# A change to a kernel

A Trainium2 kernel in Tile. Each change is traced through the code before it is run; then its result is given, and at the end why.

## The inputs

From the reference program:

~~~python
D_MODEL = 1024
BATCH = 1
SEQ = 512
DEPTH = 1
CHUNK = 64
QBLK = 128
N_MIXERS = 4
N_MEM = 256
ATT_HEADS = 16
ATT_HD = D_MODEL // ATT_HEADS
ML_HEADS = 4
ML_DK = D_MODEL // 2 // ML_HEADS
ML_DV = D_MODEL // ML_HEADS
GLA_HEADS = 4
GLA_DK = D_MODEL // 2 // GLA_HEADS
GLA_DV = D_MODEL // GLA_HEADS
GLA_RANK = 16
GLA_TAU = 16.0
XA_HEADS = 4
XA_HD = D_MODEL // XA_HEADS
D_FF = 2816
CONV_W = 3
DN_ALPHA = (2.0 * DEPTH) ** 0.25
DN_BETA = (8.0 * DEPTH) ** -0.25
LN_EPS = 1e-5
RMS_EPS = 1e-6
FOX_F_BIAS = 2.0
ML_F_BIAS = 3.0
SB_IN = 3 * D_MODEL
FOX_IN = 3 * D_MODEL + ATT_HEADS
ML_WIDTHS = [ML_HEADS * ML_DK, ML_HEADS * ML_DK, ML_HEADS * ML_DV, ML_HEADS * ML_DV, ML_HEADS, ML_HEADS]
GLA_WIDTHS = [GLA_HEADS * GLA_DK, GLA_HEADS * GLA_DK, GLA_HEADS * GLA_DV, GLA_HEADS * GLA_DV, GLA_RANK]
F32 = jnp.float32
HEAD_A = 64
N_HEADS_A = 8
C_A = N_HEADS_A * HEAD_A
R_DECAY = 64
R_ICLR = 64
R_VRES = 32
GN_EPS = HEAD_A * 1e-5
C_B = 512
C_C = 512
N_POOL_GROUPS = 4
def setup_inputs(seed=0):
    out = dict(first_inputs(seed))
    for name, value in second_inputs(seed + 1).items():
        if name != "x":
            out[name + "_2"] = value
    return out
def setup_inputs(seed=0):
    import zlib
    import numpy as np
    out = dict(_drawn_inputs(seed))
    spreads = {}
    factors = {'ffn_conv_b': 4.148,
     'rwkv_w_up_2': 28.766,
     'rwkv_a0_2': 4.333,
     'rwkv_k_k_2': 13.595,
     'rwkv_gn_b_2': 7.606,
     'rwkv_k_a_2': 2.693}
    for name, (base, spread) in spreads.items():
        noise = np.random.default_rng([zlib.crc32(name.encode()), seed]).standard_normal(out[name].shape)
        drawn = base * np.exp(spread * noise) if base else spread * noise
        out[name] = __import__('jax').numpy.asarray(drawn.astype(out[name].dtype))
    for name, factor in factors.items():
        out[name] = (out[name] * factor).astype(out[name].dtype)
    return out
~~~

## The kernel

This version passes the check below. Parts that the changes do not touch are left out, as marked.

~~~python
import math
import functools
from contextlib import ExitStack
import concourse.bass as bass
import concourse.tile as tile
from concourse import mybir
from concourse._compat import with_exitstack
from concourse.masks import make_identity
F32 = mybir.dt.float32
F32R = mybir.dt.float32r
I32 = mybir.dt.int32
AF = mybir.ActivationFunctionType
ALU = mybir.AluOpType
PSUM = bass.MemoryType.PSUM
P = 128
S = 512
D = 1024
KC = D // P
# ... lines 19 to 24 stand in the diff
ALPHA = 2.0 ** 0.25
LN_EPS = 1e-5
RMS_EPS = 1e-6
MAGIC = 0x5F3759DF
COLS = {}
_at = 0
for _n, _w in (("ffw0", 2 * NF), ("ffw1", 2 * NF), ("ffw2", 2 * NF), ("ffb", 2 * NF), ("mu", 17), ("w0", 4), ("a0", 4),
               ("k_k", 4), ("k_a", 4), ("r_k", 4), ("gn_w", 4), ("gn_b", 4), ("cw0", 4), ("cw1", 4), ("cw2", 4),
               ("pool_scale", 4), ("inv", 16)):
    COLS[_n] = _at
    _at += _w
C0 = float(math.exp(-0.5))
GN_EPS = 64e-5
def f32(ap):
    return ap.bitcast(F32)
class Split:
    def __init__(self, hi, lo):
# ... lines 42 to 50 stand in the diff
def model_kernel(ctx: ExitStack, tc: tile.TileContext, a: dict, out: bass.AP, dbg: dict):
    nc = tc.nc
    stop = dbg.get("stop")
    V, G, A, T = nc.vector, nc.gpsimd, nc.scalar, nc.tensor
    ctx.enter_context(tc.manual_schedule())
    const = ctx.enter_context(tc.tile_pool(name="const", bufs=1))
    wp = ctx.enter_context(tc.tile_pool(name="wp", bufs=1))
    big = ctx.enter_context(tc.tile_pool(name="big", bufs=1))
    sm = ctx.enter_context(tc.tile_pool(name="sm", bufs=1))
    psp = ctx.enter_context(tc.tile_pool(name="psp", bufs=1, space=PSUM))
    ALLS = slice(None)
# ... lines 62 to 68 stand in the diff
        return big.tile(shape, dt, tag="B", bufs=5, name=name)
    def big_split(name, shape):
        return Split(bigt(name + "h", shape), bigt(name + "l", shape))
    def sub(s, *idx):
        return Split(s.hi[idx], s.lo[idx])
    units = []
    spare_units = set()
    loaded, conved, taken, ringed, freed = [0], [0], [0], [0], [0]
# ... lines 77 to 80 left out
    def w_load():
        i = loaded[0]
        if i >= len(units) or i >= conved[0] + RAW * len(raw_of):
            return False
        raws[i] = raw_of[i % len(raw_of)]()
        u = units[i]
        nc.sync.dma_start(raws[i] if len(u.shape) == 2 else raws[i].rearrange("p (k m) -> p k m", m=M), u)
        loaded[0] += 1
        return True
    def w_conv():
# ... lines 91 to 106 left out
        A.copy(w.hi, raw)
        lo_of.tensor_tensor(w.lo, raw, f32(w.hi), ALU.subtract)
# ... lines 109 to 111 left out
    def w_take():
        i = taken[0]
        taken[0] += 1
        while i not in ready:
# ... lines 116 to 130 left out
    wait = dict(WAIT, **dbg.get("wait", {}))
# ... lines 132 to 148 left out
    def beside(gen, wait=0):
        back.append([gen, wait])
# ... lines 151 to 164 left out
        T.matmul(ps, l, r, start=start, stop=stop)
# ... lines 166 to 170 left out
    def mm3(ps, pairs, start=True, stop=True, ticks=True):
# ... lines 172 to 181 left out
    def split_to(x, hi, lo, eng=G):
# ... lines 183 to 185 left out
    def gemm_T(ps, w, x, t0=0, t1=S):
        wv = view(w, KC, P)
        mm3(ps, [(sub(wv, ALLS, k), sub(x, ALLS, k, slice(t0, t1))) for k in range(KC)])
    def chunk(x, n=S, tag="g"):
        ps = bank(tag, "ps_chunk")
# ... lines 191 to 193 left out
    def chunks_by_halves(tags, x):
        pss = [bank(t, "ps_lead") for t in tags]
        ws = [w_take() for _ in tags]
        for ps, w in zip(pss, ws):
# ... lines 198 to 204 left out
    def rsqrt(v, eps, fill=()):
        fill = list(fill)
        n = v.shape[1]
        new = lambda name: sm.tile([P, n], F32, tag=f"rs{n}", bufs=12, name=name)
        ve, nv, y, t = new("rs_v"), new("rs_n"), new("rs_y"), new("rs_t")
        V.tensor_scalar(ve, v, eps, None, ALU.add)
        V.tensor_scalar(nv, v, eps, -0.5, ALU.add, ALU.mult)
        V.tensor_scalar(y.bitcast(I32), ve.bitcast(I32), -0.5, float(MAGIC), ALU.mult, ALU.add)
        for _ in range(3):
            if n == 1:
                V.scalar_tensor_tensor(t, y, nv, y, ALU.mult, ALU.mult)
            else:
                V.tensor_tensor(t, y, y, ALU.mult)
                V.tensor_tensor(t, t, nv, ALU.mult)
            if fill:
                fill.pop(0)()
            V.scalar_tensor_tensor(y, t, 1.5, y, ALU.add, ALU.mult)
            if fill:
                fill.pop(0)()
        while fill:
            fill.pop(0)()
        return y
# ... lines 227 to 236 left out
    def rows_units(name, *steps):
        for n, cs in steps:
            for c in cs:
                if n:
                    spare_units.add(len(units))
                units.append(a[name][n, c])
    MEM_AT = 6
    for hp in range(NPAIR):
        if hp == MEM_AT:
            for u in range(2):
                spare_units.add(len(units))
                units.append(a["memT"][4 * u:4 * u + 4].rearrange("k p m -> p k m"))
        qk = [a["w_qk"][hp], a["w_qk"][NPAIR + hp]]
        v = lambda g: [a["w_v"][g, 0], a["w_v"][g, 1]]
        units += qk + v(0) if hp == 0 else qk + v((hp + 1) // 2) if hp % 2 and hp < 7 else qk
    units += [a["w_xk"][c] for c in range(8)]
    rows_units("w_o", (0, range(4)), (1, range(4)))
    units += [a["w_xv"][n, c] for n in range(2) for c in range(4)]
    units += [a["w_xq"][c] for c in range(8)]
    rows_units("w_xo", (0, range(3)), (1, range(3)), (0, [3]), (1, [3]))
    for f0, f1 in parts:
        for c in range(f0, f1):
            if c == KEEP_AT:
                rows_units("w_dn", (1, range(f0 // 2, f1 // 2)))
            units += [a["w_ff"][j] for j in (c, NF + c)]
        if f1 == NF:
            rows_units("w_dn", (0, range(f0 // 2, f1 // 2)))
        else:
            units += [a["w_dn"][n, c] for n in range(2) for c in range(f0 // 2, f1 // 2)]
    units += [a["w_in"][16]]
    units += [a["w_in"][4 * n + p] for p in (0, 1) for n in range(3)]
    units += [a["w_in"][c + i] for i in range(4) for c in (21, 25, 17, 29)]
    merge_units = lambda n: [u for d in range(0, 8, 2)
                             for u in (a["w_in"][41 + 8 * n + d], a["w_br"][n, d // 2], a["w_in"][42 + 8 * n + d])]
    units += merge_units(1)
    units += [a["w_in"][4 * n + p] for p in (2, 3) for n in range(3)]
    units += [a["w_in"][c + i] for i in POOLS for c in (33, 37)]
    units += [a["w_in"][12 + p] for p in range(4)]
    units += merge_units(2)
    units += [a["w_in"][41 + d] for d in range(KC)] + [a["w_br"][0, d] for d in range(4)]
    rows_units("w_out", (1, range(4)), (0, range(4)))
    xT = big_split("xT", [P, KC, S])
    yT = big_split("yT", [P, NPAIR, S])
    x_raw = {}
    at_ctx = ExitStack()
    at = at_ctx.enter_context(tc.tile_pool(name="at", bufs=1))
    def att(tag, bufs, name, shape=None, dt=F32):
        return at.tile(shape or [P, S], dt, tag=tag, bufs=bufs, name=name)
    def load_x(k):
        x_raw[k] = att("w", 5, "xr")
        nc.sync.dma_start(x_raw[k], a["xT"][k])
    def conv_x(k):
        xr = x_raw.pop(k)
        A.copy(xT.hi[:, k], xr)
        V.tensor_tensor(xT.lo[:, k], xr, f32(xT.hi[:, k]), ALU.subtract)
    om = const.tile([P, 17], F32, name="om")
# ... lines 293 to 299 stand in the diff
        V.tensor_scalar(oka, col("k_a", 0, 4), -1.0, 1.0, ALU.mult, ALU.add)
        nc.sync.dma_start(wup[0:64], a["w_up"])
        nc.sync.dma_start(wup[64:128], a["a_up"])
        G.memset(bd1, 0.0)
# ... lines 304 to 315 stand in the diff
    def first_load(c, o):
        nc.sync.dma_start(raw2[c][:, o], units[c][:, o])
    def first_conv(c, o):
        A.copy(first[c].hi[:, o], raw2[c][:, o])
        V.tensor_tensor(first[c].lo[:, o], raw2[c][:, o], f32(first[c].hi[:, o]), ALU.subtract)
    FIRST = [(0, slice(0, 256)), 0, (1, slice(0, 256)), 1, (0, slice(256, 1024)), 2, (1, slice(256, 1024)), 3, 4, 5, 6, 7]
    order = [f for f in FIRST if f not in (5, 6, 7)]
# ... lines 323 to 333 left out
    ready.update(enumerate(first))
    colp = const.tile([P, a["cols"].shape[1]], F32, name="colp")
    nc.sync.dma_start(colp, a["cols"])
    ident = const.tile([P, P], F32, name="ident")
    make_identity(nc, ident)
    masks = at.tile([P, 3, S], F32, name="masks")
    G.memset(masks, 0.0)
    for m, o in [(0, 0), (0, 384), (1, 384), (2, 128), (2, 384)]:
        G.affine_select(out=masks[:, m, o:o + P], in_=masks[:, m, o:o + P], pattern=[[-1, P]],
                        compare_op=ALU.is_gt, fill=1.0, base=0, channel_multiplier=1)
    def qk_tile(name):
        return att("qk", 7, name, dt=F32R)
    k_lo = [at.tile([P, S], F32R, name=f"kl{e}") for e in range(2)]
    for e in range(2):
        A.mul(k_lo[e][hrow(1 - e)], masks[hrow(1 - e), 0], 0.0)
    def gemm_q(ps=None):
        if ps is None:
            ps = chunk(xT)
        q = [qk_tile("q") for _ in range(2)]
        for e in range(2):
            A.copy(q[e][hrow(e)], ps[hrow(e)])
        for e in range(2):
            own = hrow(e)
            V.tensor_tensor(q[e][hrow(1 - e)], ps[own], f32(q[e][own]), ALU.subtract)
        return q
    def gemm_k(ps=None):
# ... lines 360 to 362 left out
        for o in range(2):
            for e in range(2):
                A.copy(k[e].hi[hrow((e + o) % 2)], ps[hrow(e)])
        for e in range(2):
            own = hrow(e)
            V.tensor_tensor(k[e].lo[own], ps[own], f32(k[e].hi[own]), ALU.subtract)
        return k
    vws = []
    def gemm_v(vs, t):
        if not vws:
            vws.extend(view(w_take(), 4, 256) for _ in range(2))
        ps = bank("g", "ps_v", [P, 2, 2, HD])
        mm3(ps.rearrange("p a b d -> p (a b d)"),
            [(sub(xT, ALLS, k, tok(t)), sub(vws[k // 4], ALLS, k % 4)) for k in range(KC)])
        if t == NT - 1:
# ... lines 378 to 383 left out
    def attention(hp, q, k, vs):
# ... lines 385 to 389 left out
        def weights_of(pss, m):
            keep = att("keep", 2, "keep")
# ... lines 392 to 409 left out
        pss = [bank("a", "ps_s") for _ in range(2)]
# ... lines 411 to 414 left out
        yield wait["at0"]
        for e in range(2):
# ... lines 417 to 421 left out
            yield wait["at0"]
# ... lines 423 to 425 left out
            yield wait["at1"] if e == 0 else wait["at2"]
# ... lines 427 to 440 left out
        yield wait["at3"]
        group([(0, 2, 2), (0, 3, 2), (1, 2, 2), (1, 3, 2)])
        yield wait["at3"]
# ... lines 444 to 446 left out
        yield wait["at4"]
# ... lines 448 to 456 left out
    for hp in range(NPAIR):
# ... lines 458 to 466 left out
        else:
            pss = [bank("g", "ps_chunk") for _ in range(2)]
# ... lines 469 to 482 left out
        beside(attention(hp, q, k, vs[hp // 2]), wait["as"] if hp < NPAIR - 1 else wait["as7"])
# ... lines 484 to 491 left out
        ps = chunk(memT, M)
# ... lines 493 to 512 left out
    def add_residual(ps, t, n, scale=ALPHA):
# ... lines 514 to 517 left out
    def moments(t):
        mv = sm.tile([P, 2], F32, tag="mv", bufs=4, name="mv")
        V.bn_aggr(mv, stats[t])
        return mv
    def layer_norm(pool, t, g, b):
        mv = moments(t)
# ... lines 524 to 528 left out
        for n in range(2):
            cs = slice(512 * n, 512 * n + 512)
            V.scalar_tensor_tensor(half(t, n), tmp[:, cs], rs, b[:, cs], ALU.mult, ALU.add)
    def to_T(src, hT, t, c, diag=None):
        ps = bank("b", "ps_hT", [P, 4, P])
# ... lines 534 to 543 left out
    def gemm_rows(x, finish, room, plan=PLAN, kept=()):
# ... lines 545 to 550 left out
        pss = {}
# ... lines 552 to 588 left out
    def four(name, shape, dt=F32):
        return xa.tile(shape, dt, tag="four", bufs=2, name=name)
# ... lines 591 to 593 left out
    def finish_norm(pool, gb, hT):
        def finish(t, n, ps):
            add_residual(ps, t, n)
            row_stats(t, n)
            if n == 1:
                layer_norm(pool, t, *gb)
                beside(turn(hres[:, t], hT, t), wait["turn"])
        return finish
    def eight(name, shape):
        return xa.tile(shape, F32R, tag="eight", bufs=2, name=name)
# ... lines 604 to 608 left out
    for n in range(2):
        ws = [view(w_take(), 2, 512) for _ in range(4)]
        pss = [bank(t, "ps_v2") for t in ("gg", "gc")[n]]
# ... lines 612 to 625 left out
    def memory_head(h):
        pT = Split(four("pTh", [P, 2, S], F32R), four("pTl", [P, 2, S], F32R))
        prs = []
        for t0 in (0, 2):
# ... lines 630 to 633 left out
            mx, nm, sums, ri = (sm.tile([P, 2], F32, tag=n, bufs=4, name=n) for n in ("mx", "nm", "sums", "ri"))
# ... lines 635 to 671 left out
        ps = chunk(hT)
# ... lines 673 to 702 left out
    dram = ctx.enter_context(tc.tile_pool(name="dram", bufs=1, space=bass.MemoryType.DRAM))
    x2 = dram.tile([NT, P, D], F32, name="x2")
# ... lines 705 to 714 left out
        A.activation(c, ps, AF.Identity, scale=cw(2), bias=col("ffb", j))
# ... lines 716 to 718 left out
    def gated(f, cg, cv):
# ... lines 720 to 722 left out
        yield wait["gl" if end else "gate"]
# ... lines 724 to 732 left out
    for pi, (f0, f1) in enumerate(parts):
        if pi:
            run_ahead(spare_in(bigt("wxh", [P, 8, 512]), bigt("wxl", [P, 8, 512])))
        for f in range(f0, f1):
            if f == KEEP_AT:
                kept = kept_units()
            cs = []
            for isv in range(2):
                ps = lead.pop(0)() if lead else chunk(hT)
                cs.append(conv(f + NF * isv, ps))
            beside(gated(f, *cs))
# ... lines 744 to 747 left out
        def finish_down(t, n, ps):
            add_residual(ps, t, n, None if last else ALPHA)
            if last:
                row_stats(t, n)
                if n == 1:
                    layer_norm(ff, t, ln_g, ln_b)
                    if stop != "x2":
                        beside(second_in(t, *second_norm(t)), wait[f"sn{t}"])
        def second_norm(t):
            nc.sync.dma_start(x2[t], hres[:, t])
            ms = sm.tile([P, 2], F32, tag="ms2", bufs=4, name="ms")
            hp = ff.tile([P, D], F32, tag="hp", bufs=2, name="hp")
            for n in range(2):
                cs = slice(512 * n, 512 * n + 512)
                sq = ff.tile([P, 512], F32, tag="sq", bufs=2, name="sq")
                A.activation(sq, half(t, n), AF.Square, accum_out=ms[:, n:n + 1])
                G.tensor_tensor(hp[:, cs], half(t, n), pre[:, cs], ALU.mult)
            return ms, hp
        def second_in(t, ms, hp):
            ms2 = sm.tile([P, 1], F32, tag="ms", bufs=4, name="ms2")
            V.tensor_scalar(ms2, ms[:, 0:1], ms[:, 1:2], 1.0 / D, ALU.add, ALU.mult)
            nx = rsqrt(ms2, RMS_EPS)
            diag = None
            if t < NT - 1:
                A.mul(hp, hp, nx)
            else:
                diag = ff.tile([P, P], F32, tag="diag", bufs=1, name="diag")
                V.tensor_scalar(diag, ident, nx, None, ALU.mult)
            yield wait[f"st{t}"]
            yield from turn(hp, h3T, t, diag)
# ... lines 778 to 780 left out
        else:
            for n in range(2):
                pss = [bank(t, "ps_d") for t in ("aabb" if n == 0 else "gggc")]
                for f in range(f0, f1):
                    if (f - f0) % 2 == 0:
                        w = view(w_take(), 2, 512)
                    for t in range(NT):
                        mm3(pss[t], [(sub(gated_of(f), ALLS, tok(t)), sub(w, ALLS, (f - f0) % 2))], start=f == f0, stop=f == f1 - 1)
                    if (f - f0) % 2:
                        w_done()
                for t in range(NT):
                    finish_down(t, n, pss[t])
    if stop == "x2":
        dump([hres[:, t] for t in range(NT)])
        ff_ctx.close()
        return
    until(lambda: {0, 1} <= turned)
    hT = h3T()
    lead = chunks_by_halves("ggga", hT)
    until(lambda: len(turned) == NT)
    drain()
# ... lines 802 to 817 stand in the diff
        ps = proj_in()
        s = make(name)
        A.activation(s, ps, AF.Identity, scale=om[:, j:j + 1])
        V.scalar_tensor_tensor(s[:, 1:S], ps[:, 0:S - 1], col("mu", j), s[:, 1:S], ALU.mult, ALU.add)
        return s
    def silu(x, name, ps=False, make=temp):
        sg = make(name + "_s")
        A.activation(sg, x, AF.Sigmoid)
        (V if ps else G).tensor_tensor(sg, x, sg, ALU.mult)
        return sg
    NB2 = 2
# ... lines 829 to 844 stand in the diff
        for z, (o, b) in enumerate(((sg, "w0"), (ai, "a0"))):
            ps = bank("b", "ps_wa")
            T.matmul(ps, wup[hrow(z), tok(p)], wa[hrow(z)], start=True, stop=True)
            A.activation(o, ps, AF.Sigmoid, bias=col(b, p))
        sq = slot("sq")
        A.activation(sq, k, AF.Square, scale=col("k_k", p))
        cs = slot("cs")
        V.tensor_tensor_scan(cs, reset.rearrange("p c t -> p (c t)"), sg, 0.0, ALU.mult, ALU.add)
        yield wait["p1"]
        ps = bank("b", "ps_ss")
        for t in range(NT):
            T.matmul(ps[:, 2 * t:2 * t + 2], sq[:, tok(t)], bd1[:, :, 0], start=True, stop=True)
        ss = sm.tile([P, 8], F32, tag="ss", bufs=2, name="ss")
        V.tensor_scalar(ss, ps[:, 0:8], 1e-24, None, ALU.max)
        ri = rsqrt(ss, 0.0)
        rb = slot("rb", [P, 8, HD])
        A.copy(rb, ri.unsqueeze(2).to_broadcast([P, 8, HD]))
# ... lines 862 to 870 stand in the diff
        ps = bank("b", "ps_ri")
        for t in range(NT):
            T.transpose(ps[:, tok(t)], rb[:, 2 * t:2 * t + 2].rearrange("p a b -> p (a b)"), ident)
        kk = slot("kk")
        V.scalar_tensor_tensor(kk, k, col("k_k", p), ps, ALU.mult, ALU.mult)
# ... lines 876 to 884 stand in the diff
            T.matmul(ps, bd1r.rearrange("p a b -> p (a b)"), part, start=part is rk.hi, stop=part is rk.lo)
# ... lines 886 to 899 stand in the diff
            for t in range(NT):
# ... lines 901 to 943 stand in the diff
        G.memset(xt.rearrange("p j i -> p (j i)")[:, 0::33], 1.0)
        yield
        lo_ring[0] = G
        for j in range(31):
            n = 31 - j
            tm = b2.tile([64, 256], F32, tag="tm", bufs=1, name="tm")[:, 0:(j + 1) * n].rearrange("p (c i) -> p c i", i=n)
            V.tensor_tensor(tm, ab[:, j:j + 1, j + 1:32].to_broadcast([64, j + 1, n]),
                            xt[:, 0:j + 1, j:j + 1].to_broadcast([64, j + 1, n]), ALU.mult)
            V.tensor_tensor(xt[:, 0:j + 1, j + 1:32], xt[:, 0:j + 1, j + 1:32], tm, ALU.add)
# ... lines 953 to 1058 stand in the diff
        if b:
            yield from together(*[rwkv_out(p) for p in pairs])
    def new_y(name):
        ysplit.clear()
        ycur["t"] = bigt(name, [P, 2, 4, S])
    def y_split(i, x):
        yield wait["ysp"]
        split_to(x, ycur["t"][:, 0, i], ycur["t"][:, 1, i])
        ysplit.add(i)
    def rwkv_out(p):
        o = temp("yo")
        V.scalar_tensor_tensor(o, bvs[p], col("gn_b", p), zss.pop(p), ALU.add, ALU.mult)
        yield wait["yo"]
        ya[p] = split_to(o, slot("yah", dt=F32R), slot("yal", dt=F32R))
    def short_conv(i):
        ps = proj_in()
        cu = temp("cu")
        A.copy(cu, ps)
        ps = proj_in()
        V.tensor_tensor(cu, ps, cu, ALU.mult)
        y = temp("cy")
        A.activation(y, cu, AF.Identity, scale=col("cw2", i))
        for r in (1, 0):
            V.scalar_tensor_tensor(y[:, 2 - r:S], cu[:, 0:S - 2 + r], col(f"cw{r}", i), y[:, 2 - r:S], ALU.mult, ALU.add)
        ps = proj_in()
        V.tensor_tensor(y, ps, y, ALU.mult)
        zs = silu(proj_in(), "cz", ps=True)
        G.tensor_tensor(y, y, zs, ALU.mult)
        beside(y_split(i, y), 1)
    def pool(i, pw):
        x = temp("pu")
        A.copy(x, proj_in())
        pooled = {}
        beside(pool_window(i, x, pooled))
        zs = silu(proj_in(), "pz", ps=True)
        beside(pool_mix(i, pw, pooled, zs), wait["mix"])
    def pool_window(i, x, pooled):
# ... lines 1096 to 1098 left out
        while w < win:
            s2 = temp("ps2")
            G.tensor_tensor(s2[:, w:S], s[:, w:S], s[:, 0:S - w], ALU.add)
            G.tensor_copy(s2[:, 0:w], s[:, 0:w])
            s, w = s2, 2 * w
        yield wait[f"pw{i}"]
        V.scalar_tensor_tensor(s[:, win - 1:S], s[:, win - 1:S], 1.0 / win, x[:, win - 1:S], ALU.mult, ALU.subtract)
        V.tensor_tensor(s[:, 0:win - 1], s[:, 0:win - 1], col("inv", 0, win - 1), ALU.mult)
        V.tensor_tensor(s[:, 0:win - 1], s[:, 0:win - 1], x[:, 0:win - 1], ALU.subtract)
        pooled["h"] = split_to(s, temp("plh", dt=F32R), temp("pll", dt=F32R))
    def pool_mix(i, pw, pooled, zs):
        while not pooled:
            yield
        yield wait["mx"]
        ps = bank("b", "ps_mix")
        mm3(ps, [(sub(pw, ALLS, i), pooled["h"])], ticks=False)
        V.scalar_tensor_tensor(zs, ps, col("pool_scale", i), zs, ALU.mult, ALU.mult)
        yield from y_split(i, zs)
    def gate(g):
        A.activation(g, proj_in(), AF.Sigmoid)
        return g
    def merge(n):
        if "t" not in mT:
            mT["t"] = bigt("merged", [P, KC, S], F32)
        merged = mT["t"]
        y = [sub(Split(ycur["t"][:, 0], ycur["t"][:, 1]), ALLS, i) for i in range(4)] if n else ya
        for d in range(KC):
            g = gate(temp("gate")) if n else gates[:, d]
            if d % 2 == 0:
                w = w_take()
            wv = Split(*[x.rearrange("p (c k n) -> p c k n", c=2, k=4) for x in (w.hi, w.lo)])
            if n:
                until(lambda: len(ysplit) == 4)
            ps = bank("g", "ps_br")
            mm3(ps, [(sub(wv, ALLS, d % 2, k), y[k]) for k in range(4)])
            if d % 2:
                w_done()
            if n == 1:
                V.tensor_tensor(merged[:, d], ps, g, ALU.mult)
            else:
                V.tensor_tensor(g, ps, g, ALU.mult)
                G.tensor_tensor(merged[:, d], merged[:, d], g, ALU.add)
            if n == 0 and d > 1:
                fin(d - 2)
        if n == 0:
            fin(KC - 2)
            fin(KC - 1)
    mT = {}
    ya = [None] * 4
    ps = proj_in()
    A.activation(wa, ps, AF.Identity, scale=om[:, 16:17])
    V.scalar_tensor_tensor(wa[:, 1:S], ps[:, 0:S - 1], col("mu", 16), wa[:, 1:S], ALU.mult, ALU.add)
    A.activation(wa[0:64], wa[0:64], AF.Tanh)
    def rwkv_all():
        for b in range(2):
            yield from rwkv_steps(b)
    def rwkv_in(b):
        for p in (2 * b, 2 * b + 1):
            rkv[p] = tuple(shifted(4 * n + p, "rkv"[n], slot) for n in range(3))
    beside(rwkv_all())
    rwkv_in(0)
    new_y("yb")
    for i in range(4):
        short_conv(i)
    merge(1)
    rwkv_in(1)
    pw_raw = temp("pw_raw", [P, 4, P])
    nc.sync.dma_start(pw_raw, a["pool_w"].rearrange("g c d -> c g d"))
    pw = quad("pw", [P, 2, 4, P], F32R)
    pw = split_to(pw_raw, pw[:, 0], pw[:, 1])
    new_y("yp")
    for i in POOLS:
        pool(i, pw)
    for p in range(4):
        z = shifted(12 + p, "z", temp)
        zss[p] = silu(z, "z", make=slot)
        if p < 2:
            until(lambda: p in normed)
            beside(rwkv_out(p), 2)
    merge(2)
    gates = bigt("gates", [P, KC, S], F32)
    for d in range(KC):
        gate(gates[:, d])
    drain()
    if stop == "ya":
        for p in range(4):
            t = slot("dbg")
            V.tensor_tensor(t, f32(ya[p].hi), f32(ya[p].lo), ALU.add)
            nc.sync.dma_start(out[p], t)
        return
    mg = {}
    def fin(d):
        m = mT["t"][:, d]
        mg[d] = Split(mgh[:, d], slot("mgl", dt=F32R))
        A.copy(mg[d].hi, m)
        V.tensor_tensor(mg[d].lo, m, f32(mg[d].hi), ALU.subtract)
    post = quad("post", [P, D])
    nc.sync.dma_start(post, a["post_w"][0].partition_broadcast(P))
    run_ahead(spare_in(bigt("wxh", [P, 8, 512]), bigt("wxl", [P, 8, 512])))
    raw_of.append(lambda: quad("wr", [P, 1024]))
    mgh = bigt("mgh", [P, KC, S])
    merge(0)
    xr, oh = {}, {}
    def load_xr():
        for t in range(NT):
            xr[t] = [slot("xr") for _ in range(2)]
            for z in range(2):
                nc.sync.dma_start(xr[t][z], x2[t][:, 512 * z:512 * z + 512])
    def finish_out(t, n, ps):
        cs = slice(512 * n, 512 * n + 512)
        if n == 0:
            stats[t] = sm.tile([P, 2, 6], F32, tag="bn", bufs=4, name="bn")
        V.bn_stats(stats[t][:, n], ps)
        if n == 1:
            mv = moments(t)
            ms = sm.tile([P, 1], F32, tag="ms", bufs=4, name="ms")
            V.scalar_tensor_tensor(ms, mv[:, 0:1], mv[:, 0:1], mv[:, 1:2], ALU.mult, ALU.add)
        o = oh[t, n] = temp("oh")
        def scaled(z):
            z = slice(z, z + 512 // (1 + n))
            V.tensor_tensor(o[:, z], ps[:, z], post[:, cs][:, z], ALU.mult)
        if n == 0:
            scaled(0)
            return
        rs = rsqrt(ms, RMS_EPS, [functools.partial(scaled, z) for z in (0, 256)])
        for z in (1, 0):
            cs = slice(512 * z, 512 * z + 512)
            V.scalar_tensor_tensor(xr[t][z], oh[t, z], rs, xr[t][z], ALU.mult, ALU.add)
            nc.sync.dma_start(out[0, tok(t), cs], xr[t][z])
    gemm_rows(lambda k: mg[k], finish_out, (),
              PLAN2[:2] + [load_xr] + PLAN2[2:], kept_units())
def pack(inputs):
# ... lines 1231 to 1233 left out
    def cols(w):
        k, n = w.shape
        return w.reshape(k // P, P, n // P, P).transpose(2, 1, 0, 3).reshape(n // P, P, k)
    def rows(w, n, kc):
        k, m = w.shape
        return w.reshape(k // (P * kc), kc, P, m // n, n).transpose(3, 0, 2, 1, 4).reshape(m // n, k // (P * kc), P, kc * n)
    def tok(x):
        return x.T.reshape(x.shape[1] // P, P, x.shape[0])
    x, mem = i["x"][0], i["mem"][0]
    r["xT"] = tok(x)
# ... lines 1244 to 1260 left out
    inv = np.broadcast_to((1.0 / np.arange(1, 17)).astype(np.float32), (P, 16))
# ... lines 1262 to 1287 left out
~~~

## The check

Each version is built for the chip and then run in the instruction-level simulator with its race detector on. The run must end, and the outputs must be finite and agree with the reference within bounds. A version can fail by a data race, a semaphore race, a deadlock, NaN or inf, wrong values, a read of memory that it has not written, or a refusal by the build. The simulator fills memory that was never written with NaN and refuses most reads of bytes that still belong to an earlier tile. Tile gives a tile its slot at its first write; tiles of one tag take their slots in the order in which the code first writes them, while other ready work may be reordered; a deadlock over slots is found when the kernel is built.

## Change 1, to the kernel above

~~~diff
--- before.py
+++ after.py
@@ -19,6 +19,8 @@
 NT = S // P
 M = 256
 HD = 64
+CH = 64
+NCH = S // CH
 NPAIR = 8
 FF = 2816
 NF = FF // P
@@ -42,9 +44,9 @@
         self.hi, self.lo = hi, lo
 WAIT = {
     "quant": 1550, "turn": 4, "sn0": 1, "sn1": 4, "sn2": 5, "sn3": 3, "st0": 5, "st1": 4, "st2": 5, "st3": 4,
-    "gate": 4, "p1": 2, "p2": 5, "p3": 4, "p4": 3, "ac": 2, "tk": 1, "inv": 1, "invn": 3, "pw0": 4, "pw1": 4,
-    "pw2": 6, "pw3": 7, "mx": 4, "ysp": 1, "gl": 1, "xc": 3, "av": 4, "so0": 1, "so1": 1, "pp": 1, "su": 1,
-    "ss": 1, "sy": 1, "us": 5, "ye": 3, "yo": 3, "yt": 1, "at0": 1, "at1": 1, "at2": 1, "at3": 1, "at4": 1,
+    "gate": 4, "p1": 2, "p2": 5, "p3": 4, "p4": 3, "ac": 2, "tk": 2, "inv": 1, "invn": 3, "pw0": 4, "pw1": 4,
+    "pw2": 6, "pw3": 7, "mx": 4, "ysp": 1, "gl": 1, "xc": 4, "x1": 1, "x2": 2, "x3": 2, "so": 2, "mp": 2, "pp": 1,
+    "ss": 2, "us": 3, "ye": 4, "yo": 3, "yt": 1, "at0": 1, "at1": 1, "at2": 1, "at3": 1, "at4": 1,
     "at5": 2, "mh0": 2, "mh1": 3, "mh2": 1, "mh3": 2, "mh4": 1, "mix": 2, "as7": 2, "qa": 1650, "as": 1,
 }
 @with_exitstack
@@ -62,7 +64,7 @@
     tok = lambda t: slice(t * P, (t + 1) * P)
     rows = lambda c: slice(32 * c, 32 * c + 32)
     hrow = lambda e: slice(HD * e, HD * e + HD)
-    c3 = lambda x: x.rearrange("p (c t) -> p c t", t=32)
+    c3 = lambda x: x.rearrange("p (c t) -> p c t", t=CH)
     def bank(tag, name, shape=None):
         return psp.tile(shape or [P, S], F32, tag=tag, bufs={"g": 3, "a": 2, "b": 2, "c": 1}[tag], name=name)
     def bigt(name, shape, dt=F32R):
@@ -293,7 +295,6 @@
     oka = const.tile([P, 4], F32, name="oka")
     bd1 = const.tile([P, 2, HD], F32, name="bd1")
     bd1r = const.tile([P, 2, HD], F32R, name="bd1r")
-    tri = const.tile([P, 2, 32], F32, name="tri")
     wup = const.tile([P, 512], F32, name="wup")
     def small_constants():
         V.tensor_scalar(om, col("mu", 0, 17), -1.0, 1.0, ALU.mult, ALU.add)
@@ -304,12 +305,6 @@
         for e in range(2):
             G.memset(bd1[hrow(e), e], 1.0)
         G.tensor_copy(bd1r, bd1)
-        G.memset(tri, 1.0)
-        for c in range(4):
-            for z in range(2):
-                v = tri[rows(c), z]
-                G.affine_select(out=v, in_=v, pattern=[[1, 32]], compare_op=ALU.is_gt if z == 0 else ALU.is_ge,
-                                fill=0.0, base=0, channel_multiplier=-1)
     raw2 = [wp.tile([P, 1024], F32, tag="wr", bufs=RAW, name="wr") for _ in range(2)]
     first = [Split(wp.tile([P, 1024], F32R, tag="wh", bufs=CONV, name="wh"),
                    wp.tile([P, 1024], F32R, tag="wl", bufs=CONV, name="wl")) for _ in range(2)]
@@ -802,16 +797,25 @@
     ff_ctx.close()
     b2 = ctx.enter_context(tc.tile_pool(name="b2", bufs=1))
     def slot(name, shape=None, dt=F32):
-        return b2.tile(shape or [P, S], dt, tag="p", bufs=19, name=name)
+        return b2.tile(shape or [P, S], dt, tag="p", bufs=20, name=name)
     def temp(name, shape=None, dt=F32):
         return b2.tile(shape or [P, S], dt, tag="e", bufs=6, name=name)
     def double(name):
-        return b2.tile([P, 16, 2, 32], F32, tag="d", bufs=2, name=name)
+        return b2.tile([P, NT, 4, CH], F32, tag="d", bufs=2, name=name)
     def quad(name, shape, dt=F32):
         return b2.tile(shape, dt, tag="q4", bufs=3, name=name)
-    reset = b2.tile([P, 16, 32], F32, name="reset")
+    reset = b2.tile([P, NCH, CH], F32, name="reset")
     G.memset(reset, 1.0)
     G.memset(reset[:, :, 0:1], 0.0)
+    tri = b2.tile([P, 2, CH], F32, name="tri")
+    id64 = b2.tile([P, CH], F32, name="id64")
+    G.memset(tri, 1.0)
+    for e in range(2):
+        for z in range(2):
+            v = tri[hrow(e), z]
+            G.affine_select(out=v, in_=v, pattern=[[1, CH]], compare_op=ALU.is_gt if z == 0 else ALU.is_ge,
+                            fill=0.0, base=0, channel_multiplier=-1)
+        G.tensor_copy(id64[hrow(e)], ident[hrow(e), hrow(e)])
     def proj_in():
         return lead.pop(0)() if lead else chunk(hT)
     def shifted(j, name, make):
@@ -829,16 +833,14 @@
     misc = bigt("misc", [P, 16, 2, P], F32)
     ar = misc[:, 0:8].rearrange("p (q z h) e d -> p q z (h e d)", q=2, z=2)
     vu = misc[:, 8:16]
-    states = b2.tile([P, 3, NB2, P], F32, name="states")
-    st, dk = [states[:, z] for z in range(2)], states[:, 2]
     wa = b2.tile([P, S], F32, name="wa")
-    pc = b2.tile([P, NB2, 16, 1], F32, name="pc")
+    pc = b2.tile([P, NB2, NCH, 1], F32, name="pc")
     rkv, bvs, keep = {}, {}, {}
     ycur, zss, ysplit, normed = {}, {}, set(), set()
-    kr = lambda c: slice(64 * (c % 2), 64 * (c % 2) + 32)
-    br = lambda c: slice(64 * (c % 2) + 32, 64 * (c % 2) + 64)
-    kbr = lambda c: slice(64 * (c % 2), 64 * (c % 2) + 64)
-    def rwkv_pair(p, ab, abd):
+    kr = lambda h: slice(CH * h, CH * h + CH)
+    ur = lambda h: slice(CH * (1 - h), CH * (1 - h) + CH)
+    sts = ar[:, :, 0].rearrange("p q (g d) -> p q g d", d=CH)
+    def rwkv_pair(p, ab, abd, a21):
         r, k, v = rkv.pop(p)
         q = p % NB2
         sg, ai = slot("sg"), slot("ai")
@@ -862,9 +864,9 @@
         km = slot("km")
         A.activation(km, ai, AF.Identity, scale=col("k_a", p), bias=oka[:, p:p + 1])
         G.tensor_tensor(km, k, km, ALU.mult)
-        dec = b2.tile([P, 16, 33], F32, tag="dec", bufs=1, name="dec")
+        dec = b2.tile([P, NCH, CH + 1], F32, tag="dec", bufs=1, name="dec")
         G.memset(dec[:, :, 0:1], 1.0)
-        A.activation(dec[:, :, 1:33], c3(cs), AF.Exp, scale=-C0)
+        A.activation(dec[:, :, 1:CH + 1], c3(cs), AF.Exp, scale=-C0)
         inv = slot("inv")
         A.activation(inv, cs, AF.Exp, scale=C0)
         yield wait["p2"]
@@ -876,9 +878,9 @@
         rk = slot("rk")
         V.scalar_tensor_tensor(rk, r, col("r_k", p), km, ALU.mult, ALU.mult)
         rk = split_to(rk, slot("rkh", dt=F32R), slot("rkl", dt=F32R), V)
-        G.tensor_copy(pc[:, q], dec[:, :, 32:33])
-        V.tensor_tensor(c3(ar[:, q, 0]), c3(kk), dec[:, :, 0:32], ALU.mult)
-        G.tensor_tensor(c3(ar[:, q, 1]), c3(r), dec[:, :, 1:33], ALU.mult)
+        G.tensor_copy(pc[:, q], dec[:, :, CH:CH + 1])
+        V.tensor_tensor(c3(ar[:, q, 0]), c3(kk), dec[:, :, 0:CH], ALU.mult)
+        G.tensor_tensor(c3(ar[:, q, 1]), c3(r), dec[:, :, 1:CH + 1], ALU.mult)
         yield wait["p3"]
         ps = bank("b", "ps_rk")
         for part in (rk.hi, rk.lo):
@@ -886,14 +888,16 @@
         bv = slot("bv")
         V.tensor_tensor(bv, ps, v, ALU.mult)
         bvs[p] = bv
+        th = lambda x: x.rearrange("p (t h i) -> p t h i", t=NT, h=2)
         bt, kb = slot("bt"), double("kb")
         V.scalar_tensor_tensor(bt, kk, -1.0, ai, ALU.mult, ALU.mult)
-        V.tensor_tensor(kb[:, :, 1], c3(bt), c3(inv), ALU.mult)
-        G.tensor_tensor(kb[:, :, 0], c3(km), c3(inv), ALU.mult)
+        V.tensor_tensor(kb[:, :, 1:3], th(bt), th(inv), ALU.mult)
+        G.tensor_tensor(kb[:, :, 0::3], th(km), th(inv), ALU.mult)
         kbh = double("kbh")
-        both = lambda x, h: x[:, 8 * h:8 * h + 8].rearrange("p c z i -> p c (z i)")
-        for h, eng in ((0, V), (1, G)):
-            eng.tensor_tensor(both(kbh, h), both(kb, h), pc[:, q, 8 * h:8 * h + 8].to_broadcast([P, 8, 64]), ALU.mult)
+        by_chunk = lambda x: x.rearrange("p t (h z) i -> p (t h) (z i)", h=2)
+        for o, eng in ((0, V), (4, G)):
+            eng.tensor_tensor(by_chunk(kbh)[:, o:o + 4], by_chunk(kb)[:, o:o + 4],
+                              pc[:, q, o:o + 4].to_broadcast([P, 4, P]), ALU.mult)
         yield wait["p4"]
         def tokens(src):
             ps = bank("b", "ps_tok", [P, 4, P])
@@ -901,43 +905,58 @@
                 T.transpose(ps[:, t], src[:, tok(t)], ident)
             return ps
         ps = tokens(v)
-        for c in range(4):
-            A.copy(vu[kr(c), c // 2::2, q], ps[rows(c)])
-        aa, arr = slot("aa", [P, 2, 8, 32]), slot("arr", [P, 2, 8, 32])
+        for h in range(2):
+            A.copy(vu[kr(h), h::2, q], ps[kr(h)])
+        aa, arr = ([slot(n, [P, NCH, CH]) for _ in range(2)] for n in ("aa", "arr"))
+        for o in (0, 4):
+            yield wait["tk"]
+            pss = [bank("b", "ps_ac", [P, 4, 2, CH]) for _ in range(2)]
+            for g in range(o, o + 4):
+                for e in range(2):
+                    T.matmul(pss[e][:, g - o], by_chunk(kb)[hrow(e), g], ar[hrow(e), q, :, CH * g:CH * g + CH],
+                             start=True, stop=True)
+            for e in range(2):
+                for n, d in ((0, aa), (1, arr)):
+                    V.tensor_tensor(d[e][:, o:o + 4], pss[e][:, :, n], tri[:, n:n + 1].to_broadcast([P, 4, CH]), ALU.mult)
         for e in range(2):
-            yield wait["tk"]
-            ps = bank("b", "ps_ac", [P, 8, 2, 32])
-            for g in range(16):
-                T.matmul(ps[64 * (g % 2):64 * (g % 2) + 64, g // 2], kb[hrow(e), g].rearrange("p z i -> p (z i)"),
-                         ar[hrow(e), q, :, 32 * g:32 * g + 32], start=True, stop=True)
-            for n, d in ((0, aa), (1, arr)):
-                V.tensor_tensor(d[:, e], ps[:, :, n], tri[:, n:n + 1].to_broadcast([P, 8, 32]), ALU.mult)
-            for j in range(2):
-                nc.sync.dma_start(abd[q, e, :, j].rearrange("g j i -> j g i"), aa[br(j), e])
+            for h in range(2):
+                for c in range(2):
+                    nc.sync.dma_start(abd[q, e, :, h, c].rearrange("t j i -> j t i"),
+                                      aa[e][rows(2 * (1 - h) + c), h::2, 32 * c:32 * c + 32])
+                nc.sync.dma_start(a21[rows(2 * h), q, 4 * e:4 * e + 4], aa[e][rows(2 * (1 - h)), h::2, 32:64])
         q0 = 32 * q
-        nc.sync.dma_start(ab[q0:q0 + 32], abd[q].rearrange("e g c j i -> (e g c) j i"))
+        nc.sync.dma_start(ab[q0:q0 + 32], abd[q].rearrange("e t h c j i -> (e t h c) j i"))
         yield wait["ac"]
         at_ = slot("at", [P, NT, P])
         A.copy(at_, tokens(ar[:, q, 0]))
         yield wait["tk"]
         kbt = []
         for h in range(2):
-            ps = tokens(kbh.rearrange("p c z i -> p (c z i)")[:, 512 * h:512 * h + 512])
+            ps = tokens(kbh.rearrange("p t z i -> p (t z i)")[:, 512 * h:512 * h + 512])
             kbt.append(slot("kbt", [P, 4, P]))
             A.copy(kbt[h], ps)
             yield wait["tk"]
-        keep[p] = (at_, kbt, aa, arr)
+        ps = bank("a", "ps_av", [P, NT, 2, CH])
+        for t in range(NT):
+            for e in range(2):
+                for h in range(2):
+                    T.matmul(ps[kr(h), t, e], aa[e][kr(h), 2 * t + h], vu[kr(h), 2 * t + h, q, hrow(e)],
+                             start=t == 0 and e == 0, stop=t == 3 and e == 1)
+        av = slot("av", [P, NT, P])
+        A.copy(av, ps.rearrange("p t e d -> p t (e d)"))
+        keep[p] = (at_, av, kbt, arr)
     def rwkv_steps(b):
         pairs = (2 * b, 2 * b + 1)
         ab = quad("ab", [64, 32, 32])
-        abd = dram.tile([NB2, 2, 8, 2, 32, 32], F32, name=f"abd{b}")
+        abd = dram.tile([NB2, 2, NT, 2, 2, 32, 32], F32, name=f"abd{b}")
         xtd = dram.tile([NB2, 2, NT, 4, 32, 32], F32, name=f"xtd{b}")
+        a21 = slot("a21", [P, NB2, 8, 32])
         def prepared(p):
             while p not in rkv:
                 yield
             if p % 2:
                 yield wait["pp"]
-            yield from rwkv_pair(p, ab, abd)
+            yield from rwkv_pair(p, ab, abd, a21)
         yield from together(*[prepared(p) for p in pairs])
         xt = quad("xt", [64, 32, 32])
         G.memset(xt, 0.0)
@@ -953,106 +972,122 @@
             if j % wait["invn"] == wait["invn"] - 1:
                 yield wait["inv"]
         lo_ring[0] = V
-        xc = quad("xc", [P, NB2, 8, 32])
+        xc = quad("xc", [P, 16, CH])
+        G.memset(xc[:, :, 0:32], 0.0)
         nc.sync.dma_start(xtd.rearrange("q e t c j i -> (q e t c) j i"), xt)
-        nc.sync.dma_start(xc, xtd.rearrange("q e t c j i -> (c j) q (e t) i"))
-        w1t, avs, scaled = {}, {}, []
-        def chunk_values(p):
-            at_, kbt, aa, arr = keep[p]
-            ps = bank("b", "ps_av", [P, NT, 2, HD])
-            for t in range(NT):
-                for e in range(2):
-                    for c in range(4):
-                        tb = 2 * t + c // 2
-                        T.matmul(ps[rows(c), t, e], aa[kr(c), e, tb], vu[kr(c), tb, p % NB2, hrow(e)], start=True, stop=True)
-            avs[p] = slot("av", [P, NT, P])
-            A.copy(avs[p], ps.rearrange("p t e d -> p t (e d)"))
+        for c in range(4):
+            nc.sync.dma_start(xc[rows(c), :, 32 * (c % 2):32 * (c % 2) + 32],
+                              xtd[:, :, :, c].rearrange("q e t j i -> j (q e t) i"))
+        yield wait["xc"]
+        xn, t1 = slot("xn", [P, 16, 32]), slot("t1", [P, 16, 32])
+        V.transpose(xn, xc[:, :, 0:32])
+        yield wait["x1"]
+        def blocks(l, r, of, to):
+            ps = bank("b", "ps_x", [P, 16, 32])
+            for n in range(16):
+                for h in range(2):
+                    T.matmul(ps[rows(2 * h + to), n], l[rows(2 * h + of), n], r[rows(2 * h + of), n], start=True, stop=True)
+            return ps
+        ps = blocks(a21.rearrange("p q n i -> p (q n) i"), xn, 0, 1)
+        A.copy(t1[rows(1)], ps[rows(1)])
+        V.tensor_copy(t1[rows(3)], ps[rows(3)])
+        yield wait["x2"]
+        ps = blocks(t1, xc[:, :, 32:64], 1, 0)
+        A.copy(xc[rows(0), :, 32:64], ps[rows(0)])
+        V.tensor_copy(xc[rows(2), :, 32:64], ps[rows(2)])
+        yield wait["x3"]
+        w1, mt = {}, {}
         def chunk_solve(p):
-            at_ = keep[p][0]
-            w1t[p] = slot("w1t", [P, NT, 4, 32])
-            for c in range(4):
-                ps = bank("b", "ps_w", [P, NT, 32])
+            at_, av = keep[p][:2]
+            q = p % NB2
+            pss = [bank("a", "ps_w", [P, NT, 2, CH]) for _ in range(2)]
+            for z, x in enumerate((at_, av)):
                 for t in range(NT):
                     for e in range(2):
-                        T.matmul(ps[hrow(e), t], at_[rows(c), t, hrow(e)], xc[rows(c), p % NB2, 4 * e + t], start=True, stop=True)
-                A.copy(w1t[p][:, :, c], ps)
-                if c == 1:
-                    yield wait["so0"]
-        yield wait["xc"]
+                        for h in range(2):
+                            T.matmul(pss[z][ur(h), t, e], xc[kr(h), 8 * q + 4 * e + t], x[kr(h), t, hrow(e)],
+                                     start=t == 0 and e == 0, stop=t == 3 and e == 1)
+            w1[p] = slot("w1", [P, NT, 2, CH])
+            A.copy(w1[p], pss[0])
+            for h, copy in ((0, A.copy), (1, V.tensor_copy)):
+                copy(vu[ur(h), h::2, q], pss[1][ur(h)].rearrange("p t e d -> p t (e d)"))
+        def chunk_maps(p):
+            kbt, arr = keep[p][2:]
+            q = p % NB2
+            dp = temp("dp", [P, NCH, CH])
+            G.tensor_tensor(dp, id64[:, None, :].to_broadcast([P, NCH, CH]), pc[:, q].to_broadcast([P, NCH, CH]), ALU.mult)
+            pss = [bank("b", "ps_m", [P, 2, NT, CH]) for _ in range(2)]
+            for t in range(NT):
+                for h in range(2):
+                    g = 2 * t + h
+                    for z in range(2):
+                        for e in range(2):
+                            T.matmul(pss[h][hrow(e), z, t], w1[p][ur(h), t, e],
+                                     arr[e][ur(h), g] if z else kbt[g // 4][ur(h), g % 4, hrow(e)],
+                                     start=t == 0 and z == 0, stop=t == 3 and z == 1)
+            mt[p] = slot("mt", [P, NCH, CH])
+            rt = ar[:, q, 1].rearrange("p (t h i) -> p t h i", t=NT, h=2)
+            for h in range(2):
+                V.tensor_tensor(mt[p][:, h::2], pss[h][:, 0], dp[:, h::2], ALU.add)
+                V.tensor_tensor(rt[:, :, h], pss[h][:, 1], rt[:, :, h], ALU.add)
+        def chunk_adds(p):
+            kbt = keep[p][2]
+            q = p % NB2
+            ps = bank("c", "ps_n", [P, NCH, CH])
+            for g in range(NCH - 1):
+                for e in range(2):
+                    T.matmul(ps[hrow(e), g], kbt[g // 4][:, g % 4, hrow(e)], vu[:, g, q, hrow(e)],
+                             start=g == 0, stop=g == NCH - 2)
+            A.copy(sts[:, q, 0:NCH - 1], ps[:, 0:NCH - 1])
         for p in pairs:
-            chunk_values(p)
-            yield wait["av"]
+            chunk_solve(p)
+            yield wait["so"]
         for p in pairs:
-            yield from chunk_solve(p)
-            yield wait["so1"]
-        G.memset(states[:, 0:2], 0.0)
-        def unit_scale(yt, va):
-            ri = rsqrt(va, GN_EPS)
-            G.tensor_tensor(yt, yt, ri.unsqueeze(2).to_broadcast([P, 4, HD]), ALU.mult)
-            scaled.append(yt)
-            yield
-        y = None
-        def outputs(g):
-            c, tb = g % 4, g // 2
-            s0 = st[g % 2]
-            for q, p in enumerate(pairs):
-                arr = keep[p][3]
-                T.matmul(y[rows(c), q], ar[:, q, 1, 32 * g:32 * g + 32], s0[:, q], start=True, stop=False)
-                for e in range(2):
-                    T.matmul(y[rows(c), q, hrow(e)], arr[kbr(c), e, tb], vu[kbr(c), tb, q, hrow(e)],
-                             start=False, stop=e == 1)
-        for g in range(16):
-            t, c = divmod(g, 4)
-            tb = g // 2
-            s0, s1 = st[g % 2], st[1 - g % 2]
-            ps = bank("a", "ps_u", [P, NB2, P])
+            chunk_maps(p)
+            chunk_adds(p)
+            yield wait["mp"]
+        for g in range(1, NCH - 1):
+            ps = bank("c", "ps_st", [P, NB2, CH])
             for q, p in enumerate(pairs):
                 for e in range(2):
-                    T.matmul(ps[br(c), q, hrow(e)], xc[rows(c), q, 4 * e + t], avs[p][rows(c), t, hrow(e)],
-                             start=q == 0 and e == 0, stop=g == 0 and q == 1 and e == 1)
-            if g:
-                for q, p in enumerate(pairs):
-                    T.matmul(ps[br(c), q], w1t[p][:, t, c], s0[:, q], start=False, stop=q == 1)
-            V.tensor_copy(vu[br(c), tb], ps[br(c)])
-            if g:
-                G.tensor_tensor(dk, s0, pc[:, :, g].to_broadcast([P, NB2, P]), ALU.mult)
-            yield wait["su"]
-            if g < 15:
-                ps = bank("a", "ps_st", [P, NB2, HD])
-                for q, p in enumerate(pairs):
-                    for e in range(2):
-                        T.matmul(ps[hrow(e), q], keep[p][1][tb // 4][kbr(c), tb % 4, hrow(e)], vu[kbr(c), tb, q, hrow(e)],
-                                 start=True, stop=True)
+                    T.matmul(ps[hrow(e), q], mt[p][hrow(e), g], sts[hrow(e), q, g - 1], start=q == 0, stop=q == 1)
+            V.tensor_tensor(sts[:, :, g], ps, sts[:, :, g], ALU.add)
+            yield wait["ss"]
+        ys = [bank("a", "ps_y", [P, NB2, NT, CH]) for _ in range(2)]
+        for g in range(1, NCH):
+            t, h = divmod(g, 2)
+            for q in range(2):
                 for e in range(2):
-                    d = s1[hrow(e), :, hrow(e)]
-                    if g:
-                        V.tensor_tensor(d, ps[hrow(e)], dk[hrow(e), :, hrow(e)], ALU.add)
-                    else:
-                        V.tensor_copy(d, ps[hrow(e)])
-            if c == 0:
-                y = bank("c", "ps_y", [P, NB2, P])
-            outputs(g)
-            yield wait["ss"] if c < 3 else wait["sy"]
-            if c < 3:
-                continue
-            mv = sm.tile([P, 4, 2], F32, tag="gmv", bufs=2, name="gmv")
-            for i in range(4):
-                bs = sm.tile([P, 6], F32, tag="gbs", bufs=4, name="gbs")
-                V.bn_stats(bs, y[:, i // 2, hrow(i % 2)])
-                V.bn_aggr(mv[:, i], bs)
-            yt = vu[:, 2 * t].rearrange("p q (e d) -> p (q e) d", e=2)
-            V.tensor_tensor(yt, y.rearrange("p q (e d) -> p (q e) d", e=2), mv[:, :, 0:1].to_broadcast([P, 4, HD]),
-                            ALU.subtract)
-            va = sm.tile([P, 4], F32, tag="gva", bufs=4, name="gva")
-            V.tensor_copy(va, mv[:, :, 1])
-            beside(unit_scale(yt, va), wait["us"])
+                    T.matmul(ys[e][kr(h), q, t], ar[hrow(e), q, 1, CH * g:CH * g + CH], sts[hrow(e), q, g - 1],
+                             start=q == 0 and g in (1, 2), stop=False)
+        for g in range(NCH):
+            t, h = divmod(g, 2)
+            for q, p in enumerate(pairs):
+                for e in range(2):
+                    T.matmul(ys[e][kr(h), q, t], keep[p][3][e][:, g], vu[:, g, q, hrow(e)],
+                             start=False, stop=g >= NCH - 2 and q == 1)
+        yt = vu.rearrange("p g q d -> p (g q d)")[:, 0:1024].rearrange("p (q t e d) -> p q t e d", q=2, t=NT, e=2)
+        mv = sm.tile([P, 2, 2, NT, 2], F32, tag="gmv", bufs=2, name="gmv")
+        for e in range(2):
+            for q in range(2):
+                for t in range(NT):
+                    bs = sm.tile([P, 6], F32, tag="gbs", bufs=4, name="gbs")
+                    V.bn_stats(bs, ys[e][:, q, t])
+                    V.bn_aggr(mv[:, e, q, t], bs)
+            for q in range(2):
+                V.tensor_tensor(yt[:, q, :, e], ys[e][:, q], mv[:, e, q, :, 0:1].to_broadcast([P, NT, CH]), ALU.subtract)
+        yield wait["us"]
+        va = sm.tile([P, 2, 2, NT], F32, tag="gva", bufs=2, name="gva")
+        V.tensor_copy(va, mv[:, :, :, :, 1])
+        ri = rsqrt(va.rearrange("p e q t -> p (e q t)"), GN_EPS).rearrange("p (e q t) -> p e q t", e=2, q=2)
+        for q in range(2):
+            for e in range(2):
+                G.tensor_tensor(yt[:, q, :, e], yt[:, q, :, e], ri[:, e, q].unsqueeze(2).to_broadcast([P, NT, CH]), ALU.mult)
         yield wait["ye"]
-        while len(scaled) < NT:
-            yield
         for q, p in enumerate(pairs):
             ps = bank("b", "ps_yT")
             for t in range(NT):
-                T.transpose(ps[:, tok(t)], vu[:, 2 * t, q], ident)
+                T.transpose(ps[:, tok(t)], yt[:, q, t].rearrange("p e d -> p (e d)"), ident)
             V.scalar_tensor_tensor(bvs[p], ps, col("gn_w", p), bvs[p], ALU.mult, ALU.add)
             normed.add(p)
             yield wait["yt"]
~~~

### Trace

1. Hunks in order.
 - `CH = 64`, `NCH = 8`: constants.
 - `WAIT`: drops "av", "so0", "so1", "su", "sy"; adds "x1", "x2", "x3", "so", "mp"; "tk" becomes 2.
 - `c3` regroups by 64; `tri` moves from const to b2, with a new `id64`.
 - Tag "p" has 20 bufs; `double` is [P, 4, 4, 64]; `reset`, `pc` and `dec` are reshaped.
 - `states` is removed; `sts` overlays `ar[:, :, 0]`; `kr`/`ur` replace `kr`/`br`/`kbr`.
 - `rwkv_pair`: a new k/b layout, four `aa`/`arr` slots, `a21`, and `ps_av` on tag "a".
 - `rwkv_steps`: 64-wide inverse from 32-blocks, chunk maps, seven stored states, outputs in two "a" banks, `yt` over `vu`.

2. Names. The new code asks `wait` for tk, ac, xc, x1, x2, x3, so, mp, ss, us, ye and yt, and all are keys. Printed lines no longer use `br`, `kbr`, `st`, `dk` or the dropped waits. `rwkv_steps(b)` still tests `if b:`, and nothing in the new body rebinds `b`.

3. Range. `inv` is exp(C0·cs) with cs at most 64, so exp(38.8), about 7e16; `dec` is at least about 1e-17. Masked entries of `ps_ac` are large but finite before the multiply by 0, so no inf arises. Unmasked ones are products whose exponents cancel.

4. Layout of `kb`. `kb[:, :, 1:3]` takes b for h = 0 and h = 1, and `0::3` gives indices 0 and 3, which take k. `by_chunk` makes chunk h=0 = [k, b] and h=1 = [b, k]. So k sits at `kr(h)` = 64h and b at `ur(h)` = 64(1-h). The GpSimd output has three free dims, within a 3-D pattern if the partition is carried apart; the SBUF page of the Trainium skill says partitions go as a channel count, which agrees.

5. `ps_ac`, o=0. Bank e gets only row tile `hrow(e)`, so are two row tiles ever in one bank × quadrant? No, each e has its own bank. Columns 128·(g-o) reach 511. The mask in `tri` keeps i > j (z=0) and i >= j (z=1), j being the partition within its half; both halves are filled. g=4..7 repeats this in `aa[e][:, 4:8]`.

6. DRAM route. h=0, c=1 sends `aa[e][rows(3), 0::2, 32:64]`: b rows 32..63, the lower diagonal block. h=1, c=0 sends `rows(0)`, `1::2`, columns 0:32. Partition order in `ab` is (q, e, t, h, c), and `xtd` is (q, e, t, 4) with 4 = 2h+c, which agrees. `a21[rows(2 * h), q, 4e:4e+4]` gets b rows 0..31 against columns 32..63. Only rows 0-31 and 64-95 of `a21` are written.

7. Does anything read unwritten parts of `a21`, `t1` or `xc`? `V.transpose(xn, xc[:, :, 0:32])` reads all 128 partitions of columns 0:32. The memset covers them and c = 0, 2 overwrite rows 0 and 2. The first `blocks` call has of=0 and reads `rows(0)`, `rows(2)`. The second has of=1 and reads `t1[rows(1)]`, `t1[rows(3)]`, just copied, and `xc` columns 32:64 of those rows, from DMAs c = 1, 3. The corner `xc[rows(0), :, 32:64]` is filled before `chunk_solve` reads it. No unwritten byte is read.

8. Algebra of the inverse. `xt[c, i]` holds X_ic. `xn` is X11 as [i, c]; the first product is A21·X11 on rows 1 and 3. The second contracts it with X22 stored transposed, giving [c, i] of X22·A21·X11. That is the wanted corner, with the sign already inside `bt`.

9. Written bits in `ps_av`. At t=0, e=0 both h start, h=0 on quadrants 0-1 and h=1 on 2-3. Later ones have start False on clear columns, so they overwrite. Row tile `kr(h)` writes `kr(h)` only. `chunk_solve` writes `ur(h)` from `kr(h)`, again one row tile per quadrant. In `chunk_maps` bank h is fed only from `ur(h)`; t=0, z=0 starts for each e, and z=1 finds clear columns. All 512 columns are written before the reads.

10. Maps. z=0 gives [d, d'] = sum of w1[j, d]·kbt[j, d'], plus diag(pc) from `dp`; as lhsT this applies to s0 correctly. z=1 adds the u path into `ar[:, q, 1]`, whose old contents, apart from this add, were last needed by `ps_ac` in preparation. `id64[:, None, :]` is a plain inserted axis; `ident` is written at the start.

11. States. `chunk_adds` writes g=0..6 and copies `ps[:, 0:7]`, leaving column 7 unread. `sts` overwrites `ar[:, q, 0]`: are its readers done? `tokens(ar[:, q, 0])` and `ps_ac` precede it in program order on the same tile, so Tile orders them. g=1: sts[1] += mt[1]·sts[0]; g=6 ends with sts[6].

12. Outputs. Starts are at q=0, g=1 (upper half) and g=2 (lower half). Chunk 0 gets no state term. Its columns in `kr(0)` were cleared by g=2's start over the whole bank, and g=0 of the second loop overwrites them. q=1 columns are also cleared. g=7, t=3, h=1 adds to its state term. Within bank e the first loop uses one row tile, `hrow(e)`; the second uses K=128. The PSUM page measures collisions for different row tiles of one tiling mode; the TensorE page has matmuls start and complete in program order. Mixed widths are not named there, so a small doubt remains.

13. `yt` covers `vu` chunks 0..3 (1024 of 2048 floats) and is written after all matmuls that read `vu`. bn_stats sees [P, 64] per e, q, t; `va`, 16 wide, goes through `rsqrt` with a tag rs16. Shapes of `mv` and `ri` agree. The transpose of `yt[:, q, t]` yields head dims by token.

14. PSUM tags. Two "a" banks at once in `chunk_solve` and `ys`, two "b" in `ps_ac` and `chunk_maps`: each pair is allocated, filled and emptied with no yield between. No holder spans a yield.

15. Slots of tag "p". A pair ends preparation with bv, aa×2, arr×2, at, kbt×2, av = 9, then 7; the other peaks at 9 near `rkl`; with `a21` that is 19, and bv of batch 0 could make 21 in batch 1. That needs one pair to end exactly as the other is at its `rk` stage, about 19 turns apart. Tag "d" also wants `kbh` of the first pair read before the second writes its own, and "tk" grew to 2. The scheduling helpers are left out, so neither order can be fixed here. Retained tiles afterwards are 15, with `xn` 16, falling to about 13.

16. Space. Slots +2048 B, `states` -3072 B; the rest comes to about 1,000 bytes. Growth is small.

17. Weighing. No certain fault appeared. The riskiest new access is the reading of `xc` by the 32×32 transpose and the 64-row solve, closed by `G.memset(xc[:, :, 0:32], 0.0)` and the two corner copies. What remains is a slot deadlock from interleaving, then a builder objection. The forecast is a pass.

Verdict before the run: it passes the check (chance of passing: 74 in 100).

### Result

The version deadlocked.

~~~text
DeadlockException: Deadlock detected!
Tile z_s_10226 (needed by I-10227, InstActivation from kernel.py::829) is waiting for a slot of tag 'p' of pool 'b2' (bufs=20); all of that tag's slots are held by a21_8999, arr_9490, arr_9491, arr_9722, arr_9723, at_9632, at_9875, av_9778, av_9993, bv_9394, bv_9655, kbt_9684, kbt_9711, kbt_9914, kbt_9943, yah_10132, yah_10202, yal_10133, yal_10203, z_s_10158.
If the tiles on a line above must be live at the same time, raise bufs= for their tag or give some of them another tag.
  line 1320, in kernel: build(nc, arrays, (1, S, D), {})
  line 1313, in build: with tile.TileContext(nc) as tc:
~~~

## Trying a fix

The message has tag 'p' full at 20: 4 arr, 2 at, 2 av, 4 kbt and 2 bv of batch 1 make 14, a21 15, the yah/yal of pairs 0 and 1 19, and z_s_10158 (pair 2) 20. z_s_10226, pair 3's, is the 21st. a21's last reader, `blocks`, comes later in the code and is held up behind this write, as are the last reads of the other holders, so nothing frees a slot. `a21 = slot(...)` sets it off; step 15 left out ya and zss. `xn` would then make 22. This repair takes a21, `xn` and `t1` out of 'p'. More bufs would cost 2 KiB each of unknown room. After `tokens(ar[:, q, 0])` that half of `ar` is idle until `sts`, so it can hold a21; tag 'd' is idle after preparation and one of its slots holds xn and t1.

~~~diff
--- before.py
+++ after.py
@@ -924,5 +924,4 @@
                     nc.sync.dma_start(abd[q, e, :, h, c].rearrange("t j i -> j t i"),
                                       aa[e][rows(2 * (1 - h) + c), h::2, 32 * c:32 * c + 32])
-                nc.sync.dma_start(a21[rows(2 * h), q, 4 * e:4 * e + 4], aa[e][rows(2 * (1 - h)), h::2, 32:64])
         q0 = 32 * q
         nc.sync.dma_start(ab[q0:q0 + 32], abd[q].rearrange("e t h c j i -> (e t h c) j i"))
@@ -930,4 +929,7 @@
         at_ = slot("at", [P, NT, P])
         A.copy(at_, tokens(ar[:, q, 0]))
+        for e in range(2):
+            for h in range(2):
+                nc.sync.dma_start(a21[rows(2 * h), q, 4 * e:4 * e + 4], aa[e][rows(2 * (1 - h)), h::2, 32:64])
         yield wait["tk"]
         kbt = []
@@ -951,5 +953,5 @@
         abd = dram.tile([NB2, 2, NT, 2, 2, 32, 32], F32, name=f"abd{b}")
         xtd = dram.tile([NB2, 2, NT, 4, 32, 32], F32, name=f"xtd{b}")
-        a21 = slot("a21", [P, NB2, 8, 32])
+        a21 = ar[:, :, 0, 0:256].rearrange("p q (n i) -> p q n i", i=32)
         def prepared(p):
             while p not in rkv:
@@ -980,5 +982,6 @@
                               xtd[:, :, :, c].rearrange("q e t j i -> j (q e t) i"))
         yield wait["xc"]
-        xn, t1 = slot("xn", [P, 16, 32]), slot("t1", [P, 16, 32])
+        xm = double("xm").rearrange("p t z (c i) -> p (t z c) i", c=2)
+        xn, t1 = xm[:, 0:16], xm[:, 16:32]
         V.transpose(xn, xc[:, :, 0:32])
         yield wait["x1"]
@@ -987,11 +990,12 @@
             for n in range(16):
                 for h in range(2):
-                    T.matmul(ps[rows(2 * h + to), n], l[rows(2 * h + of), n], r[rows(2 * h + of), n], start=True, stop=True)
+                    T.matmul(ps[rows(2 * h + to), n], l[n // 8][rows(2 * h + of), n % 8], r[rows(2 * h + of), n],
+                             start=True, stop=True)
             return ps
-        ps = blocks(a21.rearrange("p q n i -> p (q n) i"), xn, 0, 1)
+        ps = blocks([a21[:, q] for q in range(NB2)], xn, 0, 1)
         A.copy(t1[rows(1)], ps[rows(1)])
         V.tensor_copy(t1[rows(3)], ps[rows(3)])
         yield wait["x2"]
-        ps = blocks(t1, xc[:, :, 32:64], 1, 0)
+        ps = blocks([t1[:, 0:8], t1[:, 8:16]], xc[:, :, 32:64], 1, 0)
         A.copy(xc[rows(0), :, 32:64], ps[rows(0)])
         V.tensor_copy(xc[rows(2), :, 32:64], ps[rows(2)])
~~~

Tag 'p' now peaks at 14 + 4 + 2 = 20, exactly its bufs. The first `w1` comes after the last reads of its pair's `at` and `av`, giving 19, and `mt` stays at 19. No byte of space is added and no yield moves. `sts` overwrites a21 only after `blocks`. The new risks are a tag 'e' slot for `dp` in batch 1 and any wrong value or race that the deadlock hid, since nothing has been simulated yet. Chance of passing: 73 in 100.

The patched version passed the check.

The pass confirms that moving a21, `xn` and `t1` out of tag "p" cures the fault; it was not run on a chip. It gives up some freedom: the a21 DMAs now wait for the transposes of `ar[:, q, 0]`, and the `kb` or `kbh` of batch 1 may wait for the last `blocks` call of batch 0. By the count in the forecast "p" has no spare buffer. That forecast is wrong about `mt`: both `w1` tiles are written before the first `mt`, and the second `w1` follows the last reads of its own `at` and `av`, which makes 18. The first `mt` replaces a `w1` and also makes 18, not 19; the peak of 20 stands. No hunk was tested alone, and the run gives no occupancy figure.

## Why change 1 failed

Tile gives slots of one tag in the order in which the code writes them, and under `tc.manual_schedule()` each engine keeps the written order, so a slot cannot come from a tile whose last read is emitted after the waiting write and depends on it or on work held up behind it. Here those reads lie in `rwkv_steps(1)`, except those of the four yah and yal tiles, which lie in `merge(0)`. `rwkv_steps(1)` runs beside the main stream, which asks first at `zss[p] = silu(z, "z", make=slot)`. Before the change each pair kept at, two kbt, aa, arr and bv: 12 for two pairs, plus the 6 of the z loop and `rwkv_out`, is 18 of 19 at the end of preparation. The first `w1t`, written while its `at` is still to be read, could take the last.

On a chip. The build stops while the instructions are being ordered, so no program exists and nothing reaches a chip.

The trace in hindsight. Step 15 went wrong. It reached the right total for the retained tiles, 15, but counted only tiles that `rwkv_pair` and `rwkv_steps` make or read, and compared that with 20. It looked for 21 in batch 0's bv meeting two pairs in preparation, while at the deadlock both pairs were past it.

The other users of the tag that hold slots at the deadlock are printed and no step visited them: the z loop for four p, and `slot("yah", dt=F32R), slot("yal", dt=F32R)` in `rwkv_out`, whose results stay in `ya` until `merge(0)`. Only p = 0 and 1 wait for `normed`, so p = 2 and 3 can ask for slots while batch 1 is still between preparation and solve.

The same sum on the old code, at the end of preparation, leaves one buffer spare. With the one that the change adds, that does not cover three more kept tiles. Step 17 named a slot deadlock as the remaining risk, yet the forecast was a pass.

To carry over. When a change makes a background generator keep more tiles of a shared tag, add to its live tiles every tile of the tag that the main stream or another generator can hold or first write before the generator's releasing reads are emitted, and compare the largest number live at once with `bufs`.
